# A change to a kernel

A Trainium2 kernel in raw Bass. Each change is traced through the code before it is run; then its result is given, and at the end why.

## The inputs

From the reference program:

~~~python
D_MODEL = 1024
BATCH = 1
SEQ = 256
DEPTH = 1
HEAD_DIM = 64
N_HEADS_A = D_MODEL // (2 * HEAD_DIM)
N_HEADS_B = D_MODEL // (2 * HEAD_DIM)
WIDTH_A = N_HEADS_A * HEAD_DIM
WIDTH_B = N_HEADS_B * HEAD_DIM
MIX_WIDTH = WIDTH_A + WIDTH_B
N_IDX_HEADS = 8
IDX_DIM = 64
TOPK_MAX = 256
D_FF = 2816
N_BUCKETS = 32
MAX_DISTANCE = 128
SPARSE_BLOCK = 32
SB_BLOCK = 128
N_SUBLAYERS = 3
N_MOD = 3 * N_SUBLAYERS
EPS = 1e-6
IN_SIZES = [WIDTH_A, WIDTH_A, WIDTH_A, N_IDX_HEADS * IDX_DIM, IDX_DIM, N_IDX_HEADS,
            WIDTH_B, WIDTH_B, WIDTH_B]
IN_COLS = sum(IN_SIZES)
IN_SPLITS = list(np.cumsum(IN_SIZES)[:-1])
FOURIER_GROUPS = 4
FOURIER_WIDTH = D_MODEL // 2
FOURIER_GROUP_DIM = FOURIER_WIDTH // FOURIER_GROUPS
MLA_HEADS = 8
QK_NOPE_DIM = 64
QK_ROPE_DIM = 32
V_HEAD_DIM = (D_MODEL // 2) // MLA_HEADS
Q_LORA_RANK = 384
KV_LORA_RANK = 256
Q_BLOCK = 128
ROPE_THETA = 10000.0
NORM_EPS = 1e-6
N_ADA = 9
SPLIT_1 = FOURIER_WIDTH
SPLIT_2 = SPLIT_1 + Q_LORA_RANK
def setup_inputs(seed=0):
    out = dict(first_inputs(seed))
    for name, value in second_inputs(seed + 1).items():
        if name != "x":
            out[name + "_2"] = value
    return out
def setup_inputs(seed=0):
    import zlib
    import numpy as np
    out = dict(_drawn_inputs(seed))
    spreads = {}
    factors = {'g_out_a': 5.218,
     'g_out_b': 5.179,
     'ada_b_2': 4.914,
     'ffn1_norm_2': 8.0,
     'mix_norm_2': 8.0,
     'q_norm_2': 8.0,
     'w_q_up_2': 8.0,
     'kv_norm_2': 8.0,
     'w_kv_up_2': 3.713,
     'w_mla_out_2': 3.765,
     'ffn2_norm_2': 55.033,
     'final_norm_2': 8.753}
    for name, (base, spread) in spreads.items():
        noise = np.random.default_rng([zlib.crc32(name.encode()), seed]).standard_normal(out[name].shape)
        drawn = base * np.exp(spread * noise) if base else spread * noise
        out[name] = __import__('jax').numpy.asarray(drawn.astype(out[name].dtype))
    for name, factor in factors.items():
        out[name] = (out[name] * factor).astype(out[name].dtype)
    return out
~~~

## The kernel

This version passes the check below. Parts that the changes do not touch are left out, as marked.

~~~python
import itertools
from contextlib import ExitStack
import concourse.bass as bass
from concourse import mybir
F32 = mybir.dt.float32
F32R = mybir.dt.float32r
I32 = mybir.dt.int32
ALU = mybir.AluOpType
ACT = mybir.ActivationFunctionType
AX = mybir.AxisListType
P = 128
D = 1024
S = 256
T = S // P
KD = D // P
F = 2816
FC = 256
NC = F // FC
# ... lines 19 to 24 stand in the diff
DH = 64
Q = 32
CAUSAL = 384
TOPK = 64
BUCKETS = 32
EPS = 1e-6
# ... lines 31 to 42 left out
def program(nc, a, out):
    ctx = ExitStack()
    with ctx:
        def sb(name, shape, dt=F32):
# ... lines 47 to 53 stand in the diff
        assert nc.sbuf_base == nT_at + 4 * KD * S
        nT_both = sb("nT_both", [P, KD, 2, S], F32R)
        nT_hi, nT_lo = nT_both[:, :, 0, :], nT_both[:, :, 1, :]
        w_raw = sb("w_raw", [P, 3, PIECE])
        w_hi = sb("w_hi", [P, 3, PIECE], F32R)
        w_lo = sb("w_lo", [P, 3, PIECE], F32R)
        sil = sb("sil", [P, 2, S])
        h_act = sb("h_act", [P, 2, S])
        hT_hi = sb("hT_hi", [P, 2, S], F32R)
        hT_lo = sb("hT_lo", [P, 2, S], F32R)
        gate = sb("gate", [P, 2, D])
# ... lines 65 to 74 left out
        ident = sb("ident", [P, P])
# ... lines 76 to 79 left out
        mod_col = sb("mod_col", [P, 6, 2, KD])
        c_in = sb("c_in", [P, 2, KD])
        c_act = sb("c_act", [P, 2, KD])
        stat = sb("stat", [P, 64])
        minus_half = sb("minus_half", [P, 4])
# ... lines 85 to 90 left out
        ps = ctx.enter_context(nc.psum_tensor("ps", [P, 8, NB], F32))
# ... lines 92 to 138 left out
        bias = nT
# ... lines 140 to 153 left out
        raw_loaded = [sem(f"raw_loaded{s}") for s in range(4)]
        hi_ready = [sem(f"hi_ready{s}") for s in range(4)]
        lo_ready = [sem(f"lo_ready{s}") for s in range(4)]
        w_used = [sem(f"w_used{s}") for s in range(4)]
# ... lines 158 to 161 left out
        pool_step = sem("pool_step")
# ... lines 163 to 171 left out
        first_sum, first_mods, first_hi, first_lo = map(
# ... lines 173 to 184 left out
        sq_done = sem("sq_done")
        ki_sq = sem("ki_sq")
        rms_done = sem("rms_done")
        y_ready = sem("y_ready")
        gated_first = sem("gated_first")
        n_tr = sem("n_tr")
        n_ready = sem("n_ready")
        n_act = sem("n_act")
        h_half = sem("h_half")
        n_hi = sem("n_hi")
        n_lo = sem("n_lo")
        h_done = sem("h_done")
# ... lines 197 to 203 left out
        fsq_done = sem("fsq_done")
# ... lines 205 to 239 left out
        STAGES = ["F0", "M1", "F1", "F2", "M2", "F3"]
# ... lines 241 to 248 left out
        NORM = {"F0": 0, "M1": 1, "F1": 2, "F2": 3, "M2": 4, "F3": 5, "end": 6}
# ... lines 250 to 266 left out
        gates = {
# ... lines 268 to 270 left out
            "F3": [(0, b2[8 * D:9 * D], 0, None, 0.5)],
        }
        n_gates = {"F0": 0, "F1": 2, "F2": 4, "F3": 5}
        n_vecs = {"F0": 4, "F1": 7, "F2": 8, "F3": 9}
        gate_uses = {"F0": (0, 1), "M1": (1, 1), "F1": (0, 2), "F2": (0, 3), "M2": (1, 2), "F3": (0, 4)}
        def fold_bank(group):
            if group in FOLDS[:4]:
                return (0, 1, 4, 5)[FOLDS.index(group)]
            return 7 if group.endswith("late") else 3
        def gate_bank(group):
            return 6 if group.endswith("late") else 2
# ... lines 282 to 287 stand in the diff
        gain_at = {1: (0, 80), 2: (0, 88), 3: (1, 72), 4: (1, 80), 5: (1, 88)}
        w_in = a["w_in"][0].rearrange("(k p) n -> p k n", p=P)
        w_in2 = a["w_in_2"][0].rearrange("(k p) n -> p k n", p=P)
# ... lines 291 to 299 left out
        AFTER = {"F0": "M1", "M1": "F1", "F1": "F2", "F2": "M2", "M2": "F3", "F3": "end"}
        POST = {"F0": 0, "M1": 1, "F1": 2}
        RMS = [f"F0 {t}" for t in range(T)]
        for stage, after in AFTER.items():
            if stage == "M1":
                RMS += ["index keys", "M1 out b", "M1 out a"]
            if stage == "M2":
                RMS += ["q latent", "kv latent"]
# ... lines 308 to 314 stand in the diff
        TRB = {"F0": 0, "M1": 8, "O1": 16, "F1": 20, "F2": 28, "M2": 36, "O2": 44, "F3": 48}
        def pairs_of(f):
            return HALF_PAIRS if f == "F0" else ALL_PAIRS
        def on_act(f):
            if f == "F0":
                return [(1, pair, i) for pair in range(PAIRS) for i in range(2)]
            return [] if f in ("O1", "O2") else ON_ACT
# ... lines 322 to 325 left out
        def pair_count(f, t, pair):
            return TRB[f] + pairs_of(f).index((t, pair)) + 1
# ... lines 328 to 331 left out
        def cols_ready(e, f, t, pair):
            by_act = [j for j, at in enumerate(on_act(f)) if at[:2] == (t, pair)]
            by_dve = [j for j, at in enumerate(on_dve(f)) if at[:2] == (t, pair)]
            if by_act:
                e.wait_ge(n_act, acts_to(f) + by_act[-1] + 1)
            if by_dve:
                e.wait_ge(n_ready, n_base(f) + by_dve[-1] + 1)
        def h_parts(f):
            return (NC + 1) * FFN.index(f)
        def squares(f, t):
            return 1 + t if f == "F0" else T + 4 * (NORM[f] - 1) + 2 * t + 2
        def raw(s, n=PIECE):
            return e_raw[:, 0:n] if s == SLOT_E else w_raw[:, s, 0:n]
        def hi(s, n=PIECE):
            return e_hi[:, 0:n] if s == SLOT_E else w_hi[:, s, 0:n]
        def lo(s, n=PIECE):
            return e_lo[:, 0:n] if s == SLOT_E else w_lo[:, s, 0:n]
        def norm_bank(f, t, pair):
            if f == "F0":
                return 4 + t + 2 * (pair // 2)
            if f in ("F1", "F3"):
# ... lines 353 to 362 stand in the diff
        def gate_up(f, half, c):
            first = isinstance(c, int) and c == 0
            if half:
# ... lines 366 to 402 left out
        def used(e, piece):
            e.wait_ge(w_used[piece[0]], piece[1] + 1)
# ... lines 405 to 414 left out
        def rms_ready(e, name):
            e.wait_ge(rms_done, RMS.index(name) + 1)
# ... lines 417 to 419 left out
        def probs_ready(e, h):
            if h in PT_DVE:
                e.wait_ge(pT_dve, PT_DVE.index(h) + 1)
            else:
                e.wait_ge(pT_out, [g for g in range(H) if g not in PT_DVE].index(h) + 1)
        def output_ready(e, stage, t, n):
            if t == 0 or (stage[0] == "F" and n == 0):
                e.wait_ge(out_bank, OUT0[stage] + 2 * t + n + 1)
            else:
                used(e, last_out[stage][n])
        block = ctx.enter_context(nc.Block())
        @block.sync
        def _(sp):
# ... lines 433 to 438 left out
            def load(s, use, parts):
                raw_free(s, use)
                for dst, src in parts:
                    sp.dma_start(dst, src).then_inc(raw_loaded[s], 16)
# ... lines 443 to 447 left out
            def load_gu(f, half, c):
# ... lines 449 to 452 left out
                for g, w in enumerate((wg, wu)):
                    src = w.rearrange("(k p) n -> p k n", p=P)[:, 4 * half:4 * half + 4, bass.ds(c * FC, FC)]
                    sp.dma_start(dst[:, :, g, :], src).then_inc(raw_loaded[s], 16)
# ... lines 456 to 524 left out
            def load_opener(half):
                s, _ = gate_up("F0", half, 0)
                dst = raw(s).rearrange("p (k g n) -> p k g n", g=2, n=FC)
                for part in range(2):
                    k = slice(2 * part, 2 * part + 2)
                    for g, w in enumerate(ffn_w["F0"][:2]):
                        cols = w.rearrange("(k p) n -> p k n", p=P)[:, 4 * half:4 * half + 4, 0:FC]
                        sp.dma_start(dst[:, k, g, :], cols[:, k]).then_inc(raw_loaded[s] if part else part_loaded, 16)
            for j in range(4):
                load_first(0, j)
            for t in range(T):
                sp.dma_start(x_res[:, t, :], a["x"][0, t * P:(t + 1) * P, :]).then_inc(x_loaded, 16)
# ... lines 537 to 540 left out
            for j in range(KD):
                if j in ON_DVE[0]:
                    sp.wait_ge(first_sum, j + 1)
                else:
                    sp.wait_ge(fold_mm, FOLDS.index("rows 0") + 1)
                load_first(1, j)
            sp.wait_ge(first_hi, 1)
# ... lines 548 to 579 left out
            for i in range(1, len(GROUPS1)):
                for half in (1, 0):
                    group1(i, half)
                if i == KI + 1:
                    sp.wait_ge(n_lo, TRB["M1"] + 2 * PAIRS)
                    pitch, rows = H * CAUSAL, P // H
                    for p0 in range(0, P, rows):
                        skew = bass.AP(toe_dram.tensor, toe_dram.offset + P - 1 - p0, [[pitch - 1, rows], [CAUSAL, H], [1, S]])
                        sp.dma_start(bias[p0:p0 + rows, :, :], skew).then_inc(bias_loaded, 16)
# ... lines 589 to 597 left out
            sp.wait_ge(h_done, 2 * NORM["M2"])
# ... lines 599 to 607 left out
            ffn_loads("F3", nothing, nothing)
            sp.wait_ge(lo_ready[SLOT_E], E0["F3"] + 1)
            sp.dma_start(last_gain, a["final_norm_2"].rearrange("(a n) -> a n", a=1).broadcast_to([P, D]))\
                .then_inc(x_loaded, 16)
            for t in range(T):
                sp.wait_ge(y_ready, 24 + 2 * t + 1)
                sp.dma_start(out[0, t * P:(t + 1) * P, :], y_row[:, t, :]).then_inc(out_stored, 16)
            sp.wait_ge(out_stored, 16 * T)
        @block.gpsimd
# ... lines 617 to 623 stand in the diff
                               pattern=[[-1, P]], channel_multiplier=1).then_inc(const_ready, 1)
            def rms(name, dst, ss, s, v, more=None):
                pool.wait_ge(s, v)
                if more is None:
# ... lines 628 to 637 stand in the diff
                for t in range(T):
                    if stage in POST:
                        rms(f"post {stage} {t}", stat[:, 10 + t:11 + t], stat[:, 56 + 2 * t:57 + 2 * t], fsq_done,
                            4 * POST[stage] + 2 * t + 2, stat[:, 57 + 2 * t:58 + 2 * t])
                    norm_rms(AFTER[stage], t)
            def spread_gate(f, i):
                n = n_gates[f] + i
                pool.wait_ge(gate_small, n + 1)
                pool.dma_start(gate_dram[n].rearrange("(r q) -> r q", q=Q), gate_row[:, i, :]).then_inc(gate_stored, 16)
# ... lines 647 to 653 stand in the diff
            boundary("F0")
            rms("index keys", stat[:, 14:16], stat[:, 12:14], ki_sq, 1)
            spread_gate("F0", 1)
# ... lines 657 to 687 left out
            pool.wait_ge(sq_done, squares("end", 1) - 1)
            pool.tensor_scalar(stat[:, 1:2], stat[:, 1:2], EPS, None, ALU.add).then_inc(pool_step, 1)
            pool.wait_ge(sq_done, squares("end", 1))
            pool.tensor_tensor(stat[:, 9:10], stat[:, 5:6], minus_half[:, 0:1], ALU.pow).then_inc(rms_done, 1)
            made.append("end 1")
            assert made == RMS
        @block.scalar
        def _(act):
            copy = lambda o, i: act.activation(o, i, ACT.Copy)
            def split_hi(s, use, n=PIECE):
                act.wait_ge(raw_loaded[s], use * 32 + 32)
                wait(act, w_used[s], use)
                copy(hi(s, n), raw(s, n)).then_inc(hi_ready[s], 1)
            def norm_square(f, t):
                if f == "F0":
# ... lines 703 to 708 stand in the diff
                    act.activation(y_row[:, t, cols], x_res[:, t, cols], ACT.Square, scale=D ** -0.5,
                                   accum_out=stat[:, 2 * n + t:2 * n + t + 1]).then_inc(sq_done, 1)
# ... lines 711 to 716 stand in the diff
                        for i in mine:
                            k = 2 * j + i
                            act.activation(nT[:, k, cols], norm_at(f, t, j, i), ACT.Identity,
                                           scale=mod_col[:, NORM[f], 0, k:k + 1], bias=mod_col[:, NORM[f], 1, k:k + 1]).then_inc(n_act, 1)
                    cols_ready(act, f, t, j)
# ... lines 722 to 731 stand in the diff
            def boundary(stage, then=lambda: None):
                f = AFTER[stage]
                if stage in POST:
                    output_squares(stage, 0)
                norm_square(f, 0)
                if stage in POST:
                    output_squares(stage, 1)
                if f == "end":
                    act.wait_ge(gained, 1)
                    rms_ready(act, "end 0")
                    act.activation(y_row[:, 0, :], gained_x(0, 0, D), ACT.Copy, scale=stat[:, 8:9]).then_inc(y_ready, 1)
                    act.wait_ge(h_half, 2 * NORM[f])
                    act.activation(y_row[:, 1, 0:NB], x_res[:, 1, 0:NB], ACT.Square, scale=D ** -0.5,
                                   accum_out=stat[:, 1:2]).then_inc(sq_done, 1)
                    act.wait_ge(gained, 2)
                    rms_ready(act, "end 1")
                    act.activation(y_row[:, 1, 0:NB], gained_x(1, 0, NB), ACT.Copy, scale=stat[:, 9:10]).then_inc(y_ready, 1)
# ... lines 749 to 754 left out
            def body(f, c, extra=None):
                i = FFN.index(f) * NC
                split_hi(*down_piece(f, c - 1))
                if isinstance(c, int) and c == 1:
                    act.wait_ge(row_tr, FFN.index(f) + 1)
                    copy(hT_hi[:].rearrange("p j n -> p (j n)"), ps[:, turned_bank(f), :]).then_inc(ht_hi, 1)
                else:
                    act.wait_ge(h_ready, c + i)
                    copy(hT_hi[:], h_act[:]).then_inc(ht_hi, 1)
# ... lines 764 to 766 left out
                if wide(f, c):
                    act.wait_ge(gate_mm, wide_at(f, c))
                    act.wait_ge(h_ready, c + i)
                    copy(sil[:], ps[:, 0:2, S:2 * S]).then_inc(g_rest, 1)
# ... lines 771 to 774 left out
                    copy(h_act[:], ps[:, 2:4, S:2 * S]).then_inc(u_rest, 1)
# ... lines 776 to 782 left out
            def row_silu_out(f):
                i = FFN.index(f)
                act.wait_ge(row_mm, STAGES.index(f) + 1)
# ... lines 786 to 788 left out
            def ffn(f, next_e=None, next_b=None, n=PIECE):
                row_silu_out(f)
                if f != "F0":
                    split_hi(*gate_up(f, 1, 1))
                body(f, 1)
                if f == "F0":
                    used(act, down_piece(f, 0))
# ... lines 796 to 806 stand in the diff
                act.wait_ge(c_loaded, 16 * i + 16)
                act.activation(c_act[:, i], c_in[:, i], ACT.Silu).then_inc(c_ready, 1)
            load_c(0)
# ... lines 810 to 824 left out
            copy(toe_rows, ps[:, 0, 0:CAUSAL]).then_inc(toe_sb, 1)
# ... lines 826 to 828 left out
            for t in range(T):
                rms_ready(act, f"F0 {t}")
                act.activation(y_row[:, t, :], x_res[:, t, :], ACT.Copy, scale=stat[:, 8 + t:9 + t]).then_inc(y_ready, 2)
            def opener_hi(half, c):
                s, use = gate_up("F0", half, c)
                act.wait_ge(raw_loaded[s] if c else part_loaded, 32 if c else 32 * half + 32)
                copy(hi(s)[:, 0:D], raw(s)[:, 0:D]).then_inc(first_hi, 1)
                act.wait_ge(raw_loaded[s], use * 32 + 32)
                copy(hi(s)[:, D:PIECE], raw(s)[:, D:PIECE]).then_inc(hi_ready[s], 1)
# ... lines 838 to 850 left out
            def row_group(g, i):
                used(act, piece1(0 if g else 1, g))
                for t in range(T):
                    copy(v_row[:, i, t, :], ps[:, 2 * (g % 2) + t, :]).then_inc(grp_out, 1)
            def out_square(half, i, t, s):
                act.wait_ge(s, t + 1)
                wait(act, osq_done, 2 * i + t - 1)
                act.activation(x_junk(t), y_row[:, t, half * NB:(half + 1) * NB], ACT.Square, scale=NB ** -0.5,
                               accum_out=stat[:, 4 + 2 * i + t:5 + 2 * i + t]).then_inc(osq_done, 1)
# ... lines 860 to 878 left out
            for h in range(H):
                act.wait_ge(z_mm, h + 1)
                act.activation(e_sb[:, h, :], ps[:, 4 + h % 4, 0:CAUSAL], ACT.Abs, scale=DH ** -0.5).then_inc(z_abs, 1)
            split_hi(*piece1(0, 5))
            act.wait_ge(z_abs, H)
            act.activation(e_sb[:], e_sb[:], ACT.Exp, scale=-1.0).then_inc(z_ln, 1)
            act.wait_ge(z_ln, 1)
            for half in range(2):
                heads = slice(HALF * half, HALF * half + HALF)
                act.activation(e_sb[:, heads], e_sb[:, heads], ACT.Ln, bias=1.0).then_inc(z_ln, 1)
# ... lines 889 to 895 left out
            for h in range(H):
                if h == 4:
                    split_hi(*out1[1, 1])
                for t in range(T):
                    act.wait_ge(lmax_ready, h + 1)
                    cols = slice(0, S) if t else slice(S, CAUSAL)
                    act.activation(u_sb[:, h, cols], u_sb[:, h, cols], ACT.Exp,
                                   bias=stat[:, 16 + 2 * h + t:17 + 2 * h + t],
                                   accum_out=trig[:, 0, t, h:h + 1]).then_inc(p_exp, 1)
# ... lines 905 to 944 left out
            def lat_squares(at, n, junk, first):
                act.wait_ge(grp_out, 14 + (4 if first else 6))
                for t in range(T):
                    wait(act, lat_sq, t if first else T + t)
                    act.activation(x_junk(junk)[:, 0:n], lat[:, t, at:at + n], ACT.Square, scale=n ** -0.5,
                                   accum_out=stat[:, 4 + 2 * junk + t:5 + 2 * junk + t]).then_inc(lat_sq, 1)
# ... lines 951 to 963 left out
            act.activation(trig[:, 2], trig[:, 0], ACT.Sin, scale=0.5).then_inc(trig_done, 1)
            def cu_evict(j):
                act.wait_ge(cu_mm, j + 1)
                copy(cu[:, 2 * j:2 * j + 2, :], ps[:, j, :].rearrange("p (g n) -> p g n", n=S)).then_inc(cu_out, 1)
            act.wait_ge(lat_out, 2)
            copy(hT_hi[:], h_act[:]).then_inc(lat_hi, 1)
            cu_evict(0)
            act.wait_ge(lat_out, 5)
            copy(xq_hi, nT[:, 0:3, :]).then_inc(lat_hi, 1)
# ... lines 973 to 977 left out
            for t in range(T):
                for n in range(2):
                    copy(kv_row[:, t, n * NB:(n + 1) * NB], ps[:, 4 + 2 * t + n, :]).then_inc(up_out, 1)
# ... lines 981 to 987 left out
            copy(fr_hi, nT[:, 4:8, :]).then_inc(f_hi, 1)
# ... lines 989 to 998 left out
            for h in range(H):
# ... lines 1000 to 1002 left out
                for t in range(T):
                    act.activation(prob4[:, h % 4, t * S:(t + 1) * S], ps[:, 4 + h % 3, t * S:(t + 1) * S], ACT.Exp,
                                   bias=stat[:, 16 + 2 * h + t:17 + 2 * h + t],
                                   accum_out=trig[:, 0, t, h:h + 1]).then_inc(s_exp, 1)
# ... lines 1007 to 1010 left out
            copy(om_hi, heads_T).then_inc(om_split_hi, 1)
            hi2("mla 1")
            hi2("out 0 0")
            def y_hi(j):
                act.wait_ge(n_ready, n_base("O2") + 2 * j + 2)
                copy(nT_hi[:, 2 * j:2 * j + 2, :], nT[:, 2 * j:2 * j + 2, :]).then_inc(n_hi, 1)
# ... lines 1017 to 1030 left out
        def _(dve):
# ... lines 1032 to 1036 left out
            def split_lo(s, use, n=PIECE):
                dve.wait_ge(hi_ready[s], use + 1)
                dve.tensor_tensor(lo(s, n), raw(s, n), hi(s, n).bitcast(F32), ALU.subtract).then_inc(lo_ready[s], 1)
            def lo_begin(s, use, n):
                dve.wait_ge(hi_ready[s], use + 1)
                dve.tensor_tensor(lo(s, n), raw(s, n), hi(s, n).bitcast(F32), ALU.subtract)
            def lo_rest(s, n):
                dve.tensor_tensor(lo(s)[:, n:PIECE], raw(s)[:, n:PIECE], hi(s)[:, n:PIECE].bitcast(F32), ALU.subtract)\
                    .then_inc(lo_ready[s], 1)
            def norm_row(f, t):
                rms_ready(dve, f"{f} {t}")
                for cols in ((slice(0, 2 * P), slice(2 * P, D)) if t == 0 else (slice(0, NB), slice(NB, D))):
# ... lines 1049 to 1055 stand in the diff
                    k = 2 * pair + i
                    dve.tensor_scalar(nT[:, k, t * P:(t + 1) * P], norm_at(f, t, pair, i),
                                      cols[:, 0, k:k + 1], cols[:, 1, k:k + 1], ALU.mult, ALU.add).then_inc(n_ready, 1)
# ... lines 1059 to 1064 stand in the diff
                                         apply_transpose=True)
            def fold_all(group):
                f = group.split()[0]
# ... lines 1068 to 1074 left out
            def mods_out(f):
                dve.wait_ge(fold_mm, FOLDS.index(f) + 1)
# ... lines 1077 to 1087 left out
            def gate_out(group, i):
# ... lines 1089 to 1091 left out
                dve.wait_ge(fold_mm, FOLDS.index(group) + 1)
# ... lines 1093 to 1116 left out
            def body(f, c, mods=False, hook=None, extra=None):
# ... lines 1118 to 1124 left out
                dve.tensor_tensor(hT_lo[:], h, hT_hi[:].bitcast(F32), ALU.subtract).then_inc(ht_lo, 1)
# ... lines 1126 to 1135 left out
                if wide(f, c):
                    dve.wait_ge(g_rest, wide_at(f, c))
                    dve.tensor_tensor(sil[:], ps[:, 0:2, 0:S], sil[:], ALU.add).then_inc(g_sum, 1)
                    dve.wait_ge(u_rest, wide_at(f, c))
                    dve.tensor_tensor(h_act[:], ps[:, 2:4, 0:S], h_act[:], ALU.add).then_inc(u_sum, 1)
# ... lines 1141 to 1160 left out
            def ffn(f, next_e=None):
# ... lines 1162 to 1173 left out
                body(f, NC - 2, hook=lambda: fold_all(f))
                body(f, NC - 1, hook=lambda: outs(f), extra=next_e)
                for j in range(2):
# ... lines 1177 to 1183 stand in the diff
                if n == 0 and t == 0:
                    dve.wait_ge(gate_loaded[gate_uses[stage][0]], 16 * gate_uses[stage][1])
                cols = slice(n * NB, (n + 1) * NB)
                return dve.tensor_tensor(y_row[:, t, cols], ps[:, output_at(stage, t) + n, :], gate[:, gate_uses[stage][0], cols], ALU.mult)
            def updated(stage, t, n):
                v = slice(n * NB, (n + 1) * NB)
                if stage in POST:
                    ins = dve.scalar_tensor_tensor(x_res[:, t, v], y_row[:, t, v], stat[:, 10 + t:11 + t], x_res[:, t, v],
                                                   ALU.mult, ALU.add)
                else:
                    ins = dve.tensor_tensor(x_res[:, t, v], x_res[:, t, v], y_row[:, t, v], ALU.add)
                ins.then_inc(h_done if n else h_half, 1)
# ... lines 1196 to 1206 left out
            def second_residual(stage, between):
                dve.wait_ge(gated_first, STAGES.index(stage) + 1)
                if stage in POST:
# ... lines 1210 to 1215 left out
                updated(stage, 1, 0)
                link(gated(stage, 1, 1))
                between()
# ... lines 1219 to 1230 stand in the diff
                    dve.wait_ge(h_done, 2 * NORM[f] - 1)
                    dve.tensor_tensor(gained_x(0, 0, D), x_res[:, 0, :], last_gain, ALU.mult).then_inc(gained, 1)
                    n0, n1 = slice(0, NB), slice(NB, D)
                    link(gated(stage, 1, 0))
                    updated(stage, 1, 0)
                    dve.wait_ge(h_half, 2 * NORM[f])
                    dve.tensor_tensor(gained_x(1, 0, NB), x_res[:, 1, n0], last_gain[:, n0], ALU.mult).then_inc(gained, 1)
# ... lines 1238 to 1244 stand in the diff
                    dve.scalar_tensor_tensor(y_row[:, 1, n1], x_res[:, 1, n1], stat[:, 9:10], last_gain[:, n1],
                                             ALU.mult, ALU.mult).then_inc(y_ready, 1)
                    return
# ... lines 1248 to 1266 left out
            def first_rows(half, js):
                for j in js:
# ... lines 1269 to 1273 left out
                    dve.wait_ge(first_sum, len(ON_DVE[0]) * half + ON_DVE[half].index(j))
                    dve.scalar_tensor_tensor(first_sums, row, c, first_sums, ALU.mult, ALU.add).then_inc(first_sum, 1)
# ... lines 1276 to 1279 left out
            def first_folded(half):
                k = slice(4 * half, 4 * half + 4)
                group = f"first {half}"
                dve.wait_ge(fold_mm, FOLDS.index(group) + 1)
# ... lines 1284 to 1289 left out
            def first_out(half):
# ... lines 1291 to 1293 left out
                dve.scalar_tensor_tensor(mod_col[:, 0, 0, k], mod_col[:, 0, 0, k], 1.0,
                                         vec_col[:, 0, 72 + 4 * half:76 + 4 * half], ALU.add, ALU.mult).then_inc(first_mods, 1)
            def opener_lo(half, c):
                s, use = gate_up("F0", half, c)
                dve.wait_ge(first_hi, OPENERS.index((half, c)) + 1)
                dve.tensor_tensor(lo(s)[:, 0:D], raw(s)[:, 0:D], hi(s)[:, 0:D].bitcast(F32), ALU.subtract).then_inc(first_lo, 1)
                dve.wait_ge(hi_ready[s], use + 1)
# ... lines 1301 to 1572 left out
            dve.tensor_tensor(fr_lo, nT[:, 4:8, :], fr_hi.bitcast(F32), ALU.subtract).then_inc(f_lo, 1)
# ... lines 1574 to 1601 left out
            def gate_ya(n):
                s, use = piece2(f"fourier {n}")
                dve.wait_ge(w_used[s], use + 1)
# ... lines 1605 to 1607 left out
            def gate_yb(n):
                s, use = piece2(f"mla {n}")
                dve.wait_ge(w_used[s], use + 1)
# ... lines 1611 to 1614 left out
                dve.tensor_tensor(v, v, sig[:, :, n * NB:(n + 1) * NB], ALU.add).then_inc(yb_out, 1)
# ... lines 1616 to 1619 left out
            dve.tensor_tensor(om_lo, heads_T, om_hi.bitcast(F32), ALU.subtract).then_inc(om_split_lo, 1)
# ... lines 1621 to 1624 left out
            def y_out(j):
                dve.wait_ge(n_tr, TRB["O2"] + j + 1)
                for i in range(2):
                    dve.tensor_copy(nT[:, 2 * j + i, :], ps[:, 6 + j % 2, i * S:(i + 1) * S]).then_inc(n_ready, 1)
            def y_lo(j):
                dve.wait_ge(n_hi, TRB["O2"] + j + 1)
                k = slice(2 * j, 2 * j + 2)
                dve.tensor_tensor(nT_lo[:, k, :], nT[:, k, :], nT_hi[:, k, :].bitcast(F32), ALU.subtract).then_inc(n_lo, 1)
# ... lines 1633 to 1649 left out
        def _(pe):
# ... lines 1651 to 1656 left out
            def norm_transposes(f, t, pairs=range(PAIRS)):
                for pair in pairs:
                    if f != "F0" and t == 0:
                        if pair < 2:
                            pe.wait_ge(y_ready, 4 * NORM[f] + pair + 1)
                    elif pair % 2 == 0:
                        pe.wait_ge(y_ready, 4 * NORM[f] + 2 * t + pair // 2 + 1)
# ... lines 1664 to 1673 stand in the diff
            def row_group(s, out_banks, n, first_norm=None, k_at=None, nk=4, x=None, start=None, stop=None, tiles=range(T), ks=None):
                for k in ks or range(nk):
                    kk = k_at + k
                    norm_waits(first_norm, tiles, kk)
                    for t in tiles:
                        xh, xl = x or (nT_hi, nT_lo)
                        last = mm3(out_banks[t], xh[:, kk, t * P:(t + 1) * P], xl[:, kk, t * P:(t + 1) * P],
                                   hi(s)[:, k * n:(k + 1) * n], lo(s)[:, k * n:(k + 1) * n],
                                   start=(k == 0 and bool(start)), stop=(k == nk - 1 and bool(stop)))
                return last
# ... lines 1684 to 1700 left out
            def gate_up_half(f, half, c, mid=None, each=None):
                s, use = gate_up(f, half, c)
                weights(s, use)
                if not wide(f, c):
                    col_group(s, half, 2 if isinstance(c, int) and c == 1 else 0, mid=mid, mid_at=2, each=each).then_inc(w_used[s], 1)
# ... lines 1706 to 1719 left out
                last.then_inc(w_used[s], 1)
# ... lines 1721 to 1724 left out
            def body(f, c, mid=None, first=None):
# ... lines 1726 to 1728 left out
                elif wide(f, c):
                    pe.wait_ge(row_silu, 2 * FFN.index(f) + 2)
# ... lines 1731 to 1739 left out
            def downs(f, c):
                i = FFN.index(f) * NC
# ... lines 1742 to 1744 left out
                begin = isinstance(c, int) and c == 1
                for t in range(T):
                    for j in range(2):
# ... lines 1748 to 1759 stand in the diff
                    for j in range(2):
                        for n in range(2):
                            last = down_tile(s0, hT_hi, hT_lo, t, j, n, False, False)
                    weights(s1, use1)
                    for n in range(2):
                        for j in range(2):
                            if n == 0:
# ... lines 1767 to 1777 stand in the diff
                    if n == 0:
                        last.then_inc(out_bank, 1)
            def first_tile(f, s, o, n, half, pairs):
                for pair in pairs:
                    blocks = [(2 * pair + i, slice((2 * pair + i - 4 * half) * n, (2 * pair + i - 4 * half + 1) * n)) for i in range(2)]
                    pe.wait_ge(n_hi, pair_count(f, 0, pair))
                    for kk, cols in blocks:
                        pe.matmul(o, nT_hi[:, kk, 0:P], hi(s)[:, cols], start=(kk == 0), stop=False, skip_group_check=True)
                        pe.matmul(o, nT_hi[:, kk, 0:P], lo(s)[:, cols], start=False, stop=False, skip_group_check=True)
                    pe.wait_ge(n_lo, pair_count(f, 0, pair))
                    for kk, cols in blocks:
                        last = pe.matmul(o, nT_lo[:, kk, 0:P], hi(s)[:, cols], start=False, stop=(kk == KD - 1), skip_group_check=True)
# ... lines 1790 to 1796 stand in the diff
                        o = [ps[:, b, 0:n] for b in banks]
                        if t:
                            row_group(s, o, n, f, 4 * half, start=(half == 0), stop=(half == 1), tiles=(t,)).then_inc(w_used[s], 1)
                            continue
                        if half:
                            first_tile(f, s, o[0], n, 1, [2])
                            norm_transposes(f, 1)
# ... lines 1804 to 1806 left out
            def row_transposes(f):
                pe.wait_ge(h_ready, NC * FFN.index(f) + 1)
# ... lines 1809 to 1834 left out
            def opening():
                def rows_of(half):
# ... lines 1837 to 1844 left out
                    pe.wait_ge(first_hi, 2 * half + 1)
                    pe.wait_ge(n_hi, pair_count("F0", 0, pairs[0]))
                    products(0, 0, nT_hi, hi)
                    pe.wait_ge(hi_ready[s], use + 1)
                    pe.wait_ge(n_hi, pair_count("F0", 0, pairs[1]))
                    products(0, 1, nT_hi, hi)
                    for part in range(2):
                        pe.wait_ge(n_lo, pair_count("F0", 0, pairs[part]))
# ... lines 1853 to 1855 left out
                    for part in range(2):
                        pe.wait_ge(n_hi, pair_count("F0", 1, pairs[part]))
# ... lines 1858 to 1864 left out
                    for part in range(2):
                        pe.wait_ge(n_lo, pair_count("F0", 1, pairs[part]))
                        last = products(1, part, nT_lo, hi)
                    last.then_inc(w_used[s], 1)
                def cols_of(half, mid=None, each=None):
# ... lines 1870 to 1875 left out
                    col_group(s, half, 2, mid=between, mid_at=2, each=each).then_inc(w_used[s], 1)
# ... lines 1877 to 1890 left out
            def ffn(f):
# ... lines 1892 to 1894 left out
                    first_rows(f, [gate_up(f, half, 0) for half in range(2)], NB, [row_bank(f, t) for t in range(T)])
                    body(f, 1, mid=lambda: row_transposes(f))
                with pe.Fori(2, NC - 2) as c:
# ... lines 1898 to 1904 stand in the diff
            pe.wait_ge(const_ready, 2)
            pe.wait_ge(rel_ready, 1)
# ... lines 1907 to 1910 left out
            for b in range(2):
                last = pe.transpose(ps[:, 7, b * P:b * P + VECS[b]], vec_rows[0:VECS[b], b, :], ident[0:VECS[b], 0:VECS[b]])
# ... lines 1913 to 1929 left out
            def group_half(g, half, mid=None):
                s, use = piece1(half, g)
                weights(s, use)
                col_group(s, half, 2 * (g % 2), None, 1 if g >= KI else 0, mid).then_inc(w_used[s], 1)
            def value_half(g, half):
                s, use = piece1(half, g)
                weights(s, use)
                row_group(s, [ps[:, 2 * (g % 2) + t, :] for t in range(T)], NB, None, 4 * half,
                          start=(half == 1), stop=(half == 0)).then_inc(w_used[s], 1)
# ... lines 1939 to 1945 left out
            last.then_inc(w_used[ki_piece[0]], 1)
# ... lines 1947 to 2056 left out
            banks = [[ps[:, output_at("M1", t) + n, :] for t in range(T)] for n in range(2)]
# ... lines 2058 to 2169 left out
            def gate_rows(k):
# ... lines 2171 to 2173 left out
                if k == 3:
                    last.then_inc(w_used[s], 1)
            def linear2(name, banks, x, ks=range(4)):
# ... lines 2177 to 2179 left out
                if 3 in ks:
                    last.then_inc(w_used[s], 1)
# ... lines 2182 to 2209 left out
            def y_transposes(half):
                pe.wait_ge(yb_out, half + 1)
                for j in range(2):
# ... lines 2213 to 2219 left out
                    last.then_inc(n_tr, 1)
            y_transposes(0)
            linear2("mla 1", (4, 5), (om_hi, om_lo), (2, 3))
            banks = [[ps[:, output_at("M2", t) + n, :] for t in range(T)] for n in range(2)]
            pe.wait_ge(ya_out, 2)
            pe.wait_ge(n_lo, TRB["O2"] + 2)
            for n in range(2):
                s, use = piece2(f"out 0 {n}")
                weights(s, use)
                row_group(s, banks[n], NB, None, 0, start=True).then_inc(w_used[s], 1)
                if n == 0:
                    y_transposes(1)
            pe.wait_ge(n_lo, TRB["O2"] + 4)
            for t in range(T):
# ... lines 2234 to 2239 stand in the diff
    import math
    import numpy as np
# ... lines 2242 to 2276 left out
~~~

## The check

Each version is built for the chip and then run in the instruction-level simulator with its race detector on. The run must end, and the outputs must be finite and agree with the reference within bounds. A version can fail by a data race, a semaphore race, a deadlock, NaN or inf, wrong values, a read of memory that it has not written, or a refusal by the build. The simulator fills memory that was never written with NaN and refuses most reads of bytes that still belong to an earlier tile.

## Change 1, to the kernel above

~~~diff
--- before.py
+++ after.py
@@ -19,6 +19,7 @@
 NB = 512
 PIECE = 2048
 LO_CUT = 1408
+HI_CUT = 512
 OUT_CUT = 704
 H = 8
 HALF = H // 2
@@ -47,7 +48,8 @@
             return ctx.enter_context(nc.sbuf_tensor(name, shape, dt))
         def sem(name):
             return ctx.enter_context(nc.semaphore(name))
-        x_res = sb("x_res", [P, T, D])
+        x_and_eps = sb("x_and_eps", [P, T, D + 8])
+        x_res = x_and_eps[:, :, 8:D + 8]
         y_row = sb("y_row", [P, T, D])
         nT_at = -(-nc.sbuf_base // 32) * 32
         nT = sb("nT", [P, KD, S])
@@ -282,6 +284,8 @@
         n_ada = {"F0": 0, "F1": 8, "F2": 16, "F3": 24}
         ON_DVE = [[0, 1, 2, 3, 4, 5, 6], [0, 1, 3, 4, 5, 6]]
         ON_PE = [[7], [2, 7]]
+        TURNED_EARLY = ["M2", "F3"]
+        NEXT_B = ["F0", "F1", "F2"]
         OPENERS = [(half, c) for half in range(2) for c in range(2)]
         def folded_to(group):
             return len([g for g in FOLDS[:FOLDS.index(group) + 1] if not g.startswith("rows")])
@@ -308,7 +312,8 @@
             for t in range(T):
                 RMS += [f"post {stage} {t}"] * (stage in POST) + [f"{after} {t}"]
         PAIRS = KD // 2
-        ON_ACT = [(0, 0, 0), (0, 1, 0), (0, 1, 1), (1, 0, 0), (1, 0, 1), (1, 1, 0), (1, 1, 1)]
+        ON_ACT = [(0, 1, 0), (0, 1, 1), (1, 0, 0), (1, 0, 1), (1, 1, 0), (1, 1, 1)]
+        ON_BOTH = [(f, 0) for f in ("M1", "F2", "M2", "F3")]
         ALL_PAIRS = [(t, p) for t in range(T) for p in range(PAIRS)]
         HALF_PAIRS = [(t, 2 * half + p) for half in range(2) for t in range(T) for p in range(2)]
         NORMS = ["F0", "M1", "O1", "F1", "F2", "M2", "O2", "F3"]
@@ -353,10 +358,12 @@
                 return ((4, 5, 6, 7), (2, 3, 4, 5))[t][pair]
             return ((4, 5, 2, 3), (6, 7, 4, 5))[t][pair]
         def norm_at(f, t, pair, i):
-            if f != "F0" and (t, pair, i) == (0, 0, 1):
-                return ps[:, 1, 0:P]
             at = (2 * (pair % 2) if f == "F0" else 0) + i
             return ps[:, norm_bank(f, t, pair), at * P:(at + 1) * P]
+        def turned_twice(f, t, pair):
+            return f != "F0" and (t, pair) == (0, 0)
+        def second_at(i):
+            return ps[:, 1, i * P:(i + 1) * P]
         def wait(e, s, v):
             if not (isinstance(v, int) and v <= 0):
                 e.wait_ge(s, v)
@@ -617,7 +624,8 @@
         def _(pool):
             pool.memset(ones[:], 1.0).then_inc(pool_step, 1)
             pool.memset(minus_half[:], -0.5).then_inc(pool_step, 1)
-            pool.wait_ge(pool_step, 2)
+            pool.memset(x_and_eps[:, 0, 7:8], (EPS * D) ** 0.5).then_inc(pool_step, 1)
+            pool.wait_ge(pool_step, 3)
             pool.affine_select(out=ident[:], in_=ones[:], compare_op=ALU.is_equal, fill=0.0, base=0,
                                pattern=[[-1, P]], channel_multiplier=1).then_inc(const_ready, 1)
             pool.affine_select(out=tri[:], in_=ones[:], compare_op=ALU.is_ge, fill=0.0, base=0,
@@ -628,10 +636,16 @@
                     pool.tensor_scalar(ss, ss, EPS, None, ALU.add).then_inc(pool_step, 1)
                 else:
                     pool.tensor_scalar(ss, ss, more, EPS, ALU.add, ALU.add).then_inc(pool_step, 1)
-                pool.wait_ge(pool_step, 3 + len(made))
+                adds.append(name)
+                pool.wait_ge(pool_step, 3 + len(adds))
                 pool.tensor_tensor(dst, ss, minus_half[:, 0:dst.shape[1]], ALU.pow).then_inc(rms_done, 1)
                 made.append(name)
             def norm_rms(f, t):
+                if (f, t) in ON_BOTH:
+                    pool.wait_ge(sq_done, squares(f, t))
+                    pool.tensor_tensor(stat[:, 8:9], stat[:, 2:3], minus_half[:, 0:1], ALU.pow).then_inc(rms_done, 1)
+                    made.append(f"{f} {t}")
+                    return
                 rms(f"{f} {t}", stat[:, 8 + t:9 + t], stat[:, t:t + 1], sq_done, squares(f, t),
                     None if f == "F0" else stat[:, 2 + t:3 + t])
             def boundary(stage):
@@ -647,7 +661,7 @@
                 pool.wait_ge(gate_stored, 16 * (n + 1))
                 buf = gates[f][i][2]
                 pool.dma_start(gate[:, buf, :], gate_dram[n:n + 1].broadcast_to([P, D])).then_inc(gate_loaded[buf], 16)
-            made = []
+            made, adds = [], []
             for t in range(T):
                 norm_rms("F0", t)
             spread_gate("F0", 0)
@@ -703,6 +717,11 @@
                     act.wait_ge(x_loaded, 16 * T)
                     act.activation(y_row[:, t, :], x_res[:, t, :], ACT.Square, scale=D ** -0.5, accum_out=stat[:, t:t + 1]).then_inc(sq_done, 1)
                     return
+                if (f, t) in ON_BOTH:
+                    act.wait_ge(h_half, 2 * NORM[f] - 1)
+                    act.activation(y_row[:, 0, 0:NB], x_and_eps[:, 0, 7:NB + 7], ACT.Square, scale=D ** -0.5,
+                                   accum_out=stat[:, 0:1]).then_inc(sq_done, 1)
+                    return
                 for n in range(2):
                     act.wait_ge(h_done if n else h_half, 2 * NORM[f] - 1 + t)
                     cols = slice(n * NB, (n + 1) * NB)
@@ -711,6 +730,13 @@
             def norm_hi(f, t, pairs):
                 for j in pairs:
                     cols = slice(t * P, (t + 1) * P)
+                    if turned_twice(f, t, j):
+                        act.wait_ge(n_tr, pair_count(f, t, j))
+                        for k in range(2):
+                            last = act.activation(nT_hi[:, k, cols], second_at(k), ACT.Identity,
+                                                  scale=mod_col[:, NORM[f], 0, k:k + 1], bias=mod_col[:, NORM[f], 1, k:k + 1])
+                        last.then_inc(n_hi, 1)
+                        continue
                     mine = [i for i in range(2) if (t, j, i) in on_act(f)]
                     if mine:
                         act.wait_ge(n_tr, pair_count(f, t, j | 1 if f == "F0" else j))
@@ -722,10 +748,9 @@
                     copy(nT_hi[:, 2 * j:2 * j + 2, cols], nT[:, 2 * j:2 * j + 2, cols]).then_inc(n_hi, 1)
             def output_squares(stage, t):
                 for n in range(2):
-                    if t and n == 0:
+                    output_ready(act, stage, t, n)
+                    if t and n:
                         act.wait_ge(gated_first, STAGES.index(stage) + 1)
-                    else:
-                        output_ready(act, stage, t, n)
                     junk = x_junk(0) if t and n == 0 else y_row[:, t, n * NB:(n + 1) * NB]
                     act.activation(junk, ps[:, output_at(stage, t) + n, :], ACT.Square, scale=D ** -0.5,
                                    accum_out=stat[:, 56 + 2 * t + n:57 + 2 * t + n]).then_inc(fsq_done, 1)
@@ -796,11 +821,16 @@
                 with act.Fori(2, NC - 1) as c:
                     body(f, c)
                 body(f, NC - 1, extra=next_e and (*next_e, n))
+                if next_b:
+                    s, use = next_b
+                    act.wait_ge(raw_loaded[s], use * 32 + 32)
+                    act.wait_ge(w_used[s], use)
+                    copy(hi(s)[:, 0:HI_CUT], raw(s)[:, 0:HI_CUT]).then_inc(first_hi, 1)
                 act.wait_ge(h_ready, NC * (FFN.index(f) + 1))
                 for j in range(2):
                     copy(nT_hi[:, j, :], h_act[:, j, :]).then_inc(ht_hi, 1)
                 if next_b:
-                    split_hi(*next_b, n)
+                    copy(hi(s)[:, HI_CUT:PIECE], raw(s)[:, HI_CUT:PIECE]).then_inc(hi_ready[s], 1)
             def load_c(i):
                 act.dma_start(c_in[:, i, :], a[("c", "c_2")[i]].rearrange("a (p j) -> (a p) j", j=KD)).then_inc(c_loaded, 16)
             def silu_c(i):
@@ -1049,7 +1079,7 @@
                     dve.tensor_scalar(y_row[:, t, cols], x_res[:, t, cols], stat[:, 8 + t:9 + t], None, ALU.mult).then_inc(y_ready, 1)
             def norm_cols(f, t, pair):
                 cols = mod_col[:, NORM[f]]
-                dve.wait_ge(n_tr, pair_count(f, t, pair))
+                dve.wait_ge(n_tr, pair_count(f, t, pair + 1 if turned_twice(f, t, pair) else pair))
                 for i in range(2):
                     if (t, pair, i) in on_act(f):
                         continue
@@ -1059,6 +1089,8 @@
             def norm_lo(f, t, pair):
                 k, c = slice(2 * pair, 2 * pair + 2), slice(t * P, (t + 1) * P)
                 dve.wait_ge(n_hi, pair_count(f, t, pair))
+                if turned_twice(f, t, pair):
+                    cols_ready(dve, f, t, pair)
                 dve.tensor_tensor(nT_lo[:, k, c], nT[:, k, c], nT_hi[:, k, c].bitcast(F32), ALU.subtract).then_inc(n_lo, 1)
             def fold(acc, at, dst):
                 return dve.tensor_reduce(dst, acc[:, at:at + D].rearrange("p (r q) -> p r q", q=Q), AX.X, ALU.add,
@@ -1177,7 +1209,7 @@
                     dve.wait_ge(ht_hi, NC + h_parts(f) + j)
                     dve.tensor_tensor(nT_lo[:, j, :], h_act[:, j, :], nT_hi[:, j, :].bitcast(F32), ALU.subtract).then_inc(ht_lo, 1)
             def gated(stage, t, n):
-                if stage in POST and (t, n) != (1, 0):
+                if stage in POST:
                     dve.wait_ge(fsq_done, 4 * POST[stage] + 2 * t + n + 1)
                 else:
                     output_ready(dve, stage, t, n)
@@ -1219,12 +1251,28 @@
                 updated(stage, 1, 1)
             def boundary(stage, next_b=None):
                 f = AFTER[stage]
-                if next_b:
+                if stage in NEXT_B:
+                    s, use = next_b
+                    dve.wait_ge(first_hi, len(OPENERS) + NEXT_B.index(stage) + 1)
+                    dve.tensor_tensor(lo(s)[:, 0:HI_CUT], raw(s)[:, 0:HI_CUT], hi(s)[:, 0:HI_CUT].bitcast(F32), ALU.subtract)
+                    dve.wait_ge(hi_ready[s], use + 1)
+                    lo_rest(s, HI_CUT)
+                elif next_b:
                     lo_begin(*next_b, LO_CUT)
                 residual(stage)
-                if next_b:
+                if stage == "M1":
+                    lo_rest(next_b[0], LO_CUT)
+                if (f, 0) in ON_BOTH:
+                    rest = slice(NB - 1, D)
+                    dve.wait_ge(sq_done, squares(f, 0) - 1)
+                    dve.wait_ge(h_done, 2 * NORM[f] - 1)
+                    dve.tensor_tensor_reduce(out=y_row[:, 1, rest], in0=x_res[:, 0, rest], in1=x_res[:, 0, rest], op0=ALU.mult,
+                                             op1=ALU.add, scale=1.0 / D, scalar=stat[:, 0:1], accum_out=stat[:, 2:3]).then_inc(sq_done, 1)
+                if stage == "M2":
                     lo_rest(next_b[0], LO_CUT)
                 if f != "end":
+                    if (f, 0) in ON_BOTH:
+                        dve.wait_ge(sq_done, squares(f, 0))
                     gated(stage, 1, 0).then_inc(gated_first, 1)
                 if f == "end":
                     dve.wait_ge(x_loaded, 16 * T + 16)
@@ -1238,7 +1286,7 @@
                     link(gated(stage, 1, 1))
                     updated(stage, 1, 1)
                     dve.wait_ge(h_done, 2 * NORM[f])
-                    dve.wait_ge(pool_step, 2 + len(RMS))
+                    dve.wait_ge(pool_step, 3 + len(RMS) - len(ON_BOTH))
                     dve.tensor_tensor_reduce(out=y_row[:, 1, n1], in0=x_res[:, 1, n1], in1=x_res[:, 1, n1], op0=ALU.mult, op1=ALU.add,
                                              scale=1.0 / D, scalar=stat[:, 1:2], accum_out=stat[:, 5:6]).then_inc(sq_done, 1)
                     rms_ready(dve, "end 1")
@@ -1664,10 +1712,15 @@
                     b = norm_bank(f, t, pair)
                     if f != "F0" and t and b in (4, 5):
                         cols_ready(pe, f, 0, b - 4)
+                    if turned_twice(f, t, pair):
+                        for k in range(2):
+                            last = pe.transpose(second_at(k), y_row[:, 0, k * P:(k + 1) * P], ident[:])
+                        last.then_inc(n_tr, 1)
                     for i in range(2):
                         k = 2 * pair + i
                         last = pe.transpose(norm_at(f, t, pair, i), y_row[:, t, k * P:(k + 1) * P], ident[:])
-                    last.then_inc(n_tr, 1)
+                    if not turned_twice(f, t, pair):
+                        last.then_inc(n_tr, 1)
             def norm_waits(first_norm, tiles, kk):
                 if first_norm is not None and kk % 2 == 0:
                     pe.wait_ge(n_lo, pair_count(first_norm, max(tiles), kk // 2))
@@ -1748,12 +1801,12 @@
                         for n in range(2):
                             last = down_tile(s, hT_hi, hT_lo, t, j, n, begin and j == 0, False)
                 last.then_inc(w_used[s], 1)
-            def last_downs(f):
+            def last_downs(f, turn=None):
                 i = FFN.index(f) * NC
                 (s0, use0), (s1, use1) = down_piece(f, NC - 2), down_piece(f, NC - 1)
                 for t in range(T):
                     if t:
-                        last_tile(((s0, use0), (s1, use1)))
+                        last_tile(((s0, use0), (s1, use1)), turn)
                         return
                     weights(s0, use0)
                     pe.wait_ge(ht_lo, NC - 1 + h_parts(f))
@@ -1767,11 +1820,13 @@
                                 pe.wait_ge(ht_lo, NC + h_parts(f) + j)
                             last = down_tile(s1, nT_hi, nT_lo, t, j, n, False, j == 1)
                         last.then_inc(out_bank, 1)
-            def last_tile(pieces):
+            def last_tile(pieces, turn):
                 for n in range(2):
                     for (s, use), (xh, xl), is_last in zip(pieces, ((hT_hi, hT_lo), (nT_hi, nT_lo)), (False, True)):
                         weights(s, use)
                         for j in range(2):
+                            if turn and n and is_last and j == 1:
+                                turn()
                             last = down_tile(s, xh, xl, 1, j, n, False, is_last and j == 1)
                         if n:
                             last.then_inc(w_used[s], 1)
@@ -1790,7 +1845,7 @@
                 return last
             def first_rows(f, pieces, n, banks):
                 for t in range(T):
-                    if t == 0:
+                    if t == 0 and f not in TURNED_EARLY:
                         norm_transposes(f, t)
                     for half, (s, use) in enumerate(pieces):
                         weights(s, use)
@@ -1898,7 +1953,7 @@
                     body(f, c)
                 body(f, NC - 2)
                 body(f, NC - 1, first=lambda: sum_folds(f))
-                last_downs(f)
+                last_downs(f, (lambda: norm_transposes("M2", 0)) if AFTER[f] in TURNED_EARLY else None)
             def spin(n):
                 for _ in range(n):
                     pe.matmul(ps[:, 2, 0:P], ident[:], ones[:], start=True, stop=True, skip_group_check=True)
@@ -2234,6 +2289,11 @@
                 for n in range(2):
                     s, use = piece2(f"out 1 {n}")
                     weights(s, use)
+                    if t and n:
+                        row_group(s, banks[n], NB, None, 4, tiles=(t,), ks=range(3))
+                        norm_transposes("F3", 0)
+                        row_group(s, banks[n], NB, None, 4, stop=True, tiles=(t,), ks=[3]).then_inc(w_used[s], 1)
+                        continue
                     row_group(s, banks[n], NB, None, 4, stop=True, tiles=(t,)).then_inc(w_used[s] if t else out_bank, 1)
             ffn("F3")
 def onehot_buckets():
~~~

### Trace

1. The hunks, in order.
 - New constant `HI_CUT = 512`.
 - `x_res` becomes a view of `x_and_eps` [P, 2, 1032], columns 8 to 1031.
 - New lists `TURNED_EARLY` (M2, F3) and `NEXT_B` (F0, F1, F2).
 - `ON_ACT` loses (0,0,0). `ON_BOTH` is M1, F2, M2, F3 at t=0.
 - `norm_at` loses its bank 1 case. `second_at(i)` is bank 1.
 - Pool: a third memset (column 7, t=0), an `adds` list, and a direct pow for `ON_BOTH`.
 - ACT: a one-piece square, `nT_hi` written straight from bank 1, `output_squares` reordered, and the `next_b` high part split in two on `first_hi`.
 - DVE: pair 0 waits for one more `n_tr`, `norm_lo` waits for columns, `gated` always waits on `fsq_done` for POST stages, and a `tensor_tensor_reduce` is added in `boundary`.
 - PE: pair 0 is transposed twice, and the M2 and F3 transposes of t=0 move inside the last output tile.

2. Layout. `x_and_eps` takes 2*1032*4 = 8256 bytes against 8192, a growth of 64, which is a multiple of 32. `nT_at` rounds up to 32 and is computed after it, so the assert keeps its form. Every printed use indexes `x_res[:, t, ...]`, which a strided view serves.

3. Arithmetic of the sum of squares. ACT reads `x_and_eps[:, 0, 7:NB + 7]`: columns 7 to 518, which are the epsilon column and x 0 to 510. The scale is D**-0.5, so the column gives (EPS*D)/D = EPS. DVE takes `rest = slice(NB - 1, D)`, x 511 to 1023, with scale 1/D and start value `stat[:, 0:1]`, into `stat[:, 2:3]`. Pool raises `stat[:, 2:3]` to -0.5 into `stat[:, 8:9]`. All 1024 elements are counted once and EPS once. The column is written by Pool before `pool.wait_ge(pool_step, 3)` and the `const_ready` increments that PE waits for, long before ACT first reads it for M1. No later write touches column 7: the x DMAs and the updates go to `x_res`.

4. `pool_step` counts. There are three memsets, then each `rms` adds one and waits `3 + len(adds)` after the append. The first add gives 4, and the wait is for 3+1 = 4. At the end the adds number len(RMS) - 4, the last being that of "end 1", and DVE waits `3 + len(RMS) - len(ON_BOTH)`. The counts agree. `made` is still appended in each path, so the assert on RMS holds.

5. `sq_done`. For t=0, `squares(f,0)` = T+4(NORM-1)+2. M1 gives 4: ACT makes 3, DVE waits for `squares(f, 0) - 1` = 3 and makes 4. Can ACT's t=1 increment take the place of DVE's? ACT's t=1 square waits for `h_half` 2*NORM, which comes from `updated(stage, 1, 0)`. That follows `dve.wait_ge(sq_done, squares(f, 0))`, so the order is fixed and no semaphore race arises.

6. x and `y_row` hazards. ACT starts at `h_half` 2*NORM-1, when DVE may still be updating x 512 and up. ACT reads only up to x 510, and DVE waits `h_done` before it reads its own result. ACT's junk is y_row t=0, 0:512, whose last reader was `updated(stage,0,0)`. DVE's junk is y_row t=1, 511:1024, which overlaps `gated(stage,1,0)` at element 511. The wait on `squares(f, 0)` stands between them. ACT's square for (1,1) writes y_row t=1 512: only after `gated_first`, which comes after that same wait. `norm_row` overwrites y_row t=0 after `rms_ready`, hence after both squares.

7. `output_squares`. For (1,0) ACT now reads the bank after `output_ready`, and DVE's `gated` waits `fsq_done` 4*POST+3. Could this be a cycle? ACT's (1,0) square no longer waits for `gated_first`; only (1,1) does, and `gated(1,0)` needs only the third increment. It is no cycle, and the two engines never read the bank together. The place of `x_junk` is left out. ACT reaches this write after the h_half wait of `norm_square`, so DVE's earlier FFN work is behind it.

8. Pair 0 transposed twice. PE writes bank 1, two blocks, and increments `n_tr`. It then writes bank `norm_bank` (4) without an increment, and pair 1's increment covers both. ACT waits the first count and reads only bank 1. DVE waits `pair + 1` and reads only bank 4. The Trainium skill states that matmuls start and complete in program order, so pair 1's increment implies bank 4 is written. No `on_act` entry remains for pair 0, so DVE writes both nT blocks. `norm_lo` waits for `n_hi` and for its own `n_ready` through `cols_ready`. lo = nT - nT_hi corrects any rounding difference between the two engines. Bank 4's reuse at t=1 waits `cols_ready(pe, f, 0, 0)`. The next PE writes of bank 1 come after the first tile, and so after the wait for `n_hi` of pair 0 in `first_tile`.

9. Early transposes for M2. PE is in `last_tile`, n=1, last piece, before j=1. Do the banks collide? `norm_bank("M2", 0, ·)` is 4, 5, 2, 3, plus bank 1. The t=1 norm banks 6, 7 and the ordering of the old code suggest that the open t=1 outputs lie in 6 and 7, though `output_at` is left out. Banks 4 and 5 were read by the t=0 gating before `y_ready`. Does ACT clobber the operand still being streamed? `down_tile(s, nT_hi, nT_lo, 1, 1, ...)` takes token tile 1, columns 128 to 255 if it slices by t, while `norm_hi` and `norm_lo` for t=0 write columns 0 to 127. They are disjoint.

10. Does the turn deadlock? It needs `y_ready` for t=0. DVE must pass `gated("F2",1,0)`, which waits `out_bank` OUT0+3, and PE makes that after n=0, before the turn. `gated(1,1)` needs PE's end, but it sits in `second_residual`. `norm_row` for t=0 should come before it; those lines are left out.

11. Early transposes for F3. `row_group` with `ks=range(3)`, then `[3]`: k=3 carries the stop and the `w_used` increment, and each k is done once. Banks 4 to 7 and 1 are written. F3's t=1 norm banks 2, 3 and the use of 4 to 7 by "mla 1" and `y_out` suggest outputs in 0 to 3, with t=1 in 2 and 3. Bank 1 (t=0) is read before `y_ready`. `gated("M2",1,0)` waits `w_used` of out 1 0, given before the turn. `first_rows` skips the t=0 transposes for both stages, so `n_tr` counts stay whole.

12. `first_hi`. The openers give 4; F0, F1, F2 give 5, 6, 7; DVE waits `len(OPENERS) + index + 1` = 5, 6, 7. ACT now waits `w_used[s]` before it writes the last `ht_hi`. Would that hang? Only if `next_b` sat in one of the two down slots. `last_downs` needs those two distinct slots at once; the slot tables are left out, and a gate/up slot is released before `h_ready`. `hi` is complete to PIECE at `hi_ready`, and `lo_rest(s, HI_CUT)` covers 512 to 2048 after that wait. For M1 and M2 `lo_rest` still runs once each.

13. Weighing. No printed line gives a fault. The riskiest new access is the t=0 write of `nT_hi` and banks 1 to 5 while PE still has the last down product to run. It closes by column halves, by the `y_ready` wait and by `out_bank` being incremented before the turn. What remains open is slot placement and the place of `norm_row` in left-out lines. The forecast is a pass, with a deadlock around the early turn as the main alternative.

Verdict before the run: it passes the check (chance of passing: 77 in 100).

### Result

The version passed the check. It also gave the right result on a Trainium2 chip.

## Why change 1 passed

A near version failed with a data race:

~~~text
RaceCondition: Single-core race (core 0)
WRITE(y_row) without proper synchronization with prior op WRITE(y_row) which is DVE instruction #147, but this WRITE is only synchronized with DVE instructions through #145.
Prior Instruction I-2051 : DVE TENSOR_TENSOR_REDUCE wait:S[h_done]>=1 out=[dt.float32@y_row_set+1535:[[2048, 128], [1, 513]], dt.float32@stat_set+2:[[64, 128], [1, 1]]] in=[dt.float32@x_and_eps_set+519:[[2064, 128], [1, 513]], dt.float32@x_and_eps_set+519:[[2064, 128], [1, 513]], dt.float32@stat_set:[[64, 128], [1, 1]], 0.0009765625] isa_opcode=174 verify=True op_name=TENSOR_TENSOR_REDUCE rd1_en=True subdim=0 shape=CustomDveShape.TTSS imm2=0.0 row=1 perf_max=0 stateful=False 
[cut]
~~~

From that version to this one:

~~~diff
--- before.py
+++ after.py
@@ -750,4 +750,6 @@
                 for n in range(2):
                     output_ready(act, stage, t, n)
+                    if t and n:
+                        act.wait_ge(gated_first, STAGES.index(stage) + 1)
                     junk = x_junk(0) if t and n == 0 else y_row[:, t, n * NB:(n + 1) * NB]
                     act.activation(junk, ps[:, output_at(stage, t) + n, :], ACT.Square, scale=D ** -0.5,
~~~

The tightest place is the scratch half of `y_row` in the F0 boundary. DVE's new `tensor_tensor_reduce` writes `y_row[:, 1, rest]` with `rest = slice(NB - 1, D)`: offset 1024+511 = 1535, 513 elements, exactly the printed operand. ACT's `output_squares(stage, 1)` writes its n=1 junk to `y_row[:, 1, 512:1024]`, inside that range.

`output_ready` orders ACT behind PE only. The earlier `h_half` wait in `norm_square` orders it behind the first `updated`, which is before the reduce. The near version had nothing more. The message says the later write was synchronized with DVE only through #145, while the reduce is #147. The later instruction is cut, but the only lines that differ add a wait just before ACT's n=1 square, and with them the race is gone, which points to that square as the partner.

The added `if t and n:` wait on `gated_first` closes it. That semaphore is raised by `gated(stage, 1, 0)`, which DVE issues after `dve.wait_ge(sq_done, squares(f, 0))`, and that count needs the reduce's own completion. The same DVE wait orders `gated(stage, 1, 0)` behind the reduce at their shared element 511. The n=0 square uses `x_junk(0)` and can go ahead.

The deciding rule, from the message and the code: two writes to the same bytes by two engines need a wait chain through the first write's completion. Before the change the `gated_first` wait stood at n=0 and preceded both squares, and no such reduce wrote there.

The trace in hindsight. The forecast was right. Step 6 decided it: it found the reduce's junk at 511:1024, the ACT square for (1,1) on 512 upward, and `gated_first` behind the `squares(f, 0)` wait. The near run confirms that the `gated_first` wait carries the order. Step 7 correctly found no cycle in the reordered squares. Left-out lines carried parts of steps 7 (`x_junk`), 8 (reuse of bank 1), 9 and 11 (`output_at`), 10 (place of `norm_row`) and 12 (slot tables). The pass settles the deadlock doubts of steps 10 and 12 for this build, and the simulator found no fault in the bank and scratch placement. The closing step ranked the early turn as riskiest; the near failure lay in step 6's place.

To carry over. When a reduction's throwaway output is placed in a buffer that another engine also uses as scratch, check that the other engine's next write waits on something raised after that reduction completes, especially where the same change moves or narrows an existing wait.
